# Transformer block with attention, recurrent mixers and product-key expert retrieval

A Trainium2 kernel in raw Bass, and a series of changes to it. Each change is traced through the code, then its result is given.

The kernel places every buffer by hand and orders the engines with named semaphores; weight tiles stream through a ring of four slots. A first part works in buffers from the stack `one`, and two further layers, with recurrent mixers, attention and an expert step, use buffers from the stack `two`. In the expert step the tensor engine scores each query half against 128 keys, and the vector engine picks 16 per side and then 16 of the 256 pairs for each of eight heads. GpSimd gathers the chosen rows into the four-slot rings `downs` and `ups`; the vector engine takes dot products, the scalar engine applies the gelu and builds diagonal matrices, and the tensor engine accumulates the weighted `ups` rows in PSUM. The counts `down_loaded`, `dots_done`, `gelu_ready`, `coef_ready`, `diag_ready`, `up_loaded` and `ups_used` order this exchange.

## The inputs

The reference program's inputs, by name, type and shape:

~~~text
x: float32 [1, 256, 1024]
c: float32 [1, 1024]
w_ada: float32 [1, 1024, 9216]
b_ada: float32 [1, 9216]
ffn1_pre_g: float32 [1, 1024]
ffn1_post_g: float32 [1, 1024]
ffn1_w_gate: float32 [1, 1024, 2816]
ffn1_w_up: float32 [1, 1024, 2816]
ffn1_w_down: float32 [1, 2816, 1024]
mix_pre_g: float32 [1, 1024]
mix_post_g: float32 [1, 1024]
w_in: float32 [1, 1024, 3144]
rel_bias: float32 [32, 8]
lru_conv_w: float32 [1, 4, 512]
lru_conv_b: float32 [1, 512]
lru_w_a: float32 [1, 8, 64, 64]
lru_b_a: float32 [1, 512]
lru_w_i: float32 [1, 8, 64, 64]
lru_b_i: float32 [1, 512]
lru_lambda: float32 [1, 512]
attn_out_g: float32 [1, 512]
lru_out_g: float32 [1, 512]
w_out: float32 [1, 1024, 1024]
ffn2_pre_g: float32 [1, 1024]
ffn2_post_g: float32 [1, 1024]
ffn2_w_gate: float32 [1, 1024, 2816]
ffn2_w_up: float32 [1, 1024, 2816]
ffn2_w_down: float32 [1, 2816, 1024]
attn_norm_w_2: float32 [2, 1024]
w_in_2: float32 [2, 1024, 3462]
hgrn_lower_bounds_2: float32 [2, 256]
hgrn_norm_w_2: float32 [2, 64]
q_norm_w_2: float32 [2, 64]
k_norm_w_2: float32 [2, 64]
rel_bias_2: float32 [32, 6]
ssm_conv_w_2: float32 [2, 4, 896]
ssm_conv_b_2: float32 [2, 896]
ssm_dt_bias_2: float32 [2, 6]
ssm_a_log_2: float32 [2, 6]
ssm_d_2: float32 [2, 6]
ssm_norm_w_2: float32 [2, 384]
w_out_2: float32 [2, 1024, 1024]
ffn_norm_w_2: float32 [2, 1024]
peer_w_query_2: float32 [2, 1024, 1024]
peer_sub_keys_2: float32 [2, 2, 128, 64]
peer_down_2: float32 [2, 16384, 1024]
peer_up_2: float32 [2, 16384, 1024]
~~~

## The kernel

This version passes the check below. Parts that the changes do not touch are left out, as marked.

~~~python
from contextlib import ExitStack
import numpy as np
import concourse.bass as bass
from concourse import mybir
F32 = mybir.dt.float32
U32 = mybir.dt.uint32
ALU = mybir.AluOpType
ACT = mybir.ActivationFunctionType
AX = mybir.AxisListType
P = 128
S = 256
TB = S // P
D = 1024
KC = D // P
EPS = 1e-6
TILE = 2048
SLOTS = 4
BANK = 512
NEG = -1e30
D_FF = 2816
FT = D_FF // P
N_MOD = 9
HEADS = 8
DH = 64
D_ATTN = 512
TOPK = 64
ABSENT, TAKEN = -3.0e38, -3.3e38
LAYERS = 2
A2 = 6
M2 = 6
EXPERT_HEADS = 8
NKEYS = 128
K16 = 16
PICKS = EXPERT_HEADS * K16
RING = 4
STREAM = [("ada", 36), ("gu1", FT), ("dn1", FT // 2), ("in1", 11), ("v1", 2), ("out1", 4), ("gu2", FT), ("dn2", FT // 2)]
for _l in range(LAYERS):
    STREAM += [(f"in_{_l}", 10), (f"tok_{_l}", 4), (f"out_{_l}", 4), (f"query_{_l}", 4)]
FIRST, TILES = {}, 0
# ... lines 40 to 42 left out
G_Q, G_K, G_QI, G_KI, G_X, G_G = 0, 4, 8, 12, 13, 17
G_HQ, G_HF, G_HI, G_AQ, G_AK, G_XBC = 0, 2, 4, 6, 9, 12
def columns(spec):
    at, out = 0, {}
    for name, n in spec:
        out[name] = at
        at += n
    return out, at
# ... lines 51 to 53 left out
SMALL2 = [("attn_norm", 8), ("ffn_norm", 8), ("mix_g", 8), ("qn", 1), ("kn", 1), ("conv_w", 28), ("conv_b", 7),
          ("dt_b", 6), ("a_log", 6), ("d", 6), ("w_dt", 48), ("keys", 128)]
C1, W1 = columns(SMALL1)
C2, W2 = columns(SMALL2)
CONST = [("ident", P), ("ones", P), ("blk64", P), ("half", 2), ("t5", BANK), ("dil", BANK), ("chunk", TB * S),
         ("tri", TB * S), ("trineg", TB * S), ("iota", K16), ("eps", 1)]
CC, WC = columns(CONST)
def program(nc, wts, small1, small2, consts, x_in, lb_in, normrow, down, up, out):
    ctx = ExitStack()
    with ctx:
        def sb(name, shape, dt=F32, stack=ctx):
            return stack.enter_context(nc.sbuf_tensor(name, shape, dt))
        def sem(name):
            return ctx.enter_context(nc.semaphore(name))
        cst = sb("cst", [P, WC])
        x = sb("x", [P, TB, D])
        xn = sb("xn", [P, TB, D])
        hT = sb("hT", [P, KC, S])
        ring = sb("ring", [P, SLOTS, TILE])
        bias_d0 = sb("bias_d0", [P, A2, P])
        bias_d1 = sb("bias_d1", [P, A2, S])
        stat = sb("stat", [P, 64])
        lgt = sb("lgt", [P, 2, S])
        prb = sb("prb", [P, 2, S])
        prT = sb("prT", [P, 2, S])
        nmax = sb("nmax", [P, 2])
        sums = sb("sums", [P, 16 + 12 * LAYERS])
        rsum = sb("rsum", [P, 8])
        T = ctx.enter_context(nc.psum_tensor("T", [P, 4, BANK], F32))
        Y = ctx.enter_context(nc.psum_tensor("Y", [P, 4, BANK], F32))
        strip_t5 = nc.dram_tensor("strip_t5", (P, HEADS * BANK), F32, kind="Internal").ap()
        strip_dil = nc.dram_tensor("strip_dil", (P, A2 * BANK), F32, kind="Internal").ap()
        def C(name, n=None, rows=P):
            w = dict(CONST)[name]
            return cst[0:rows, CC[name]:CC[name] + (w if n is None else n)]
        ident = C("ident")
        names = """tiles_used x_loaded smalls_loaded consts_loaded x_ready squares_done normed transposed hT_by_vector
            hT_by_scalar y_squares c_act ada_sums post_cols rows_summed rows_ready strips_summed strips_copied
            strips_stored bias_loaded gate_silu act_ready proj_copied v_summed v_copied idx_logits idx_relu idx_added
            mask_ready bias_masked logits_ready max_ready exp_ready probs_T probs_copied values_summed attn_scaled
            attn_squares attn_normed attn_T attn_by_scalar lru_exp_lam lru_conv lru_gates lru_gates_sig lru_rate lru_decay
            lru_mult_in lru_mult lru_root squares_summed y_summed attn_summed head_sums head_roots qk_roots lru_gelu lru_out lru_sq lru_sumsq lru_merged
            chain_v smalls2_loaded layer_small tok_copied forget_sig forget_ready bc_ready d_ready
            state_ready prod_ready hgrn_summed o_squares hg_silu hgrn_ready qk_squares qk_sums qk_normed xbc_conv xbc_silu
            dt_exp dt_ready cum_ready xs_T xs_ready decay_in decay_exp score_ready w_ready ssm_summed z_silu ssm_y ssm_sq
            mix_ready mixT_ready q_copied scores_ready s_copied topk_ready gate_exp idx_ready index_staged gather_starts coef_in
            coef_ready diag_ready ups_used dots_done gelu_ready norm_row_loaded out_stored""".split()
        m = {n: sem(n) for n in names}
        tile_loaded = [sem(f"tile_loaded{i}") for i in range(SLOTS)]
        down_loaded = [sem(f"down_loaded{i}") for i in range(RING)]
        up_loaded = [sem(f"up_loaded{i}") for i in range(RING)]
        one = ExitStack()
        s1 = sb("s1", [P, W1], stack=one)
        actT = sb("actT", [P, FT, S], stack=one)
        rows = sb("rows", [P, 3, D], stack=one)
        bias_t0 = sb("bias_t0", [P, HEADS, P], stack=one)
        bias_t1 = sb("bias_t1", [P, HEADS, S], stack=one)
        masked = sb("masked", [P, HEADS, S], stack=one)
# ... lines 112 to 135 left out
        dts = sb("dts", [P, 128], stack=two)
        downs = sb("downs", [P, RING, D], stack=two)
        ups = sb("ups", [P, RING, D], stack=two)
        htok = tok
        topi = sb("topi", [P, 2, 256], U32, stack=two)
        topf = scr2[:, 6144:8192].rearrange("p (a n) -> p a n", a=8)
        idx = sb("idx", [P, TB, PICKS], U32, stack=two)
        gate = sb("gate", [P, TB, PICKS], stack=two)
        dots = sb("dots", [P, RING], stack=two)
        slot_idx = sb("slot_idx", [P, RING], U32, stack=two)
        coef = sb("coef", [P, 2, RING], stack=two)
        diag = sb("diag", [P, RING, P], stack=two)
        two.close()
        def o1(name, a=0, n=1, rows=P):
            return s1[0:rows, C1[name] + a:C1[name] + a + n]
        def o2(l, name, a=0, n=1, rows=P):
            return s2[0:rows, l, C2[name] + a:C2[name] + a + n]
        class Chain:
            def __init__(self, eng, counter):
                self.eng, self.counter, self.n = eng, counter, 0
            def __call__(self, ins):
                self.n += 1
                ins.then_inc(self.counter, 1)
                self.eng.wait_ge(self.counter, self.n)
        def scoreb(g, s):
            return (Y[:, 3, 0:256] if s == 0 else Y[:, 3, 256:384]) if g == 0 else (T[:, 3, 0:256] if s == 0 else T[:, 3, 256:384])
        def head_norm(v, V, blocks, tmp, heads, width, n):
            for tb, o in enumerate(blocks):
                V(v.tensor_tensor(tmp, o, o, ALU.mult))
                V(v.tensor_reduce(stat[:, 28 + tb * heads:28 + (tb + 1) * heads], tmp, AX.X, ALU.add))
            v.sem_inc(m["head_sums"], 1)
            v.wait_ge(m["head_roots"], n)
            V(v.reciprocal(stat[:, 28:28 + TB * heads], stat[:, 28:28 + TB * heads]))
            for tb, o in enumerate(blocks):
                r = stat[:, 28 + tb * heads:28 + (tb + 1) * heads]
                V(v.tensor_tensor(o, o, r.unsqueeze(2).to_broadcast([P, heads, width]), ALU.mult))
        def attention_scalar(act, u0, heads, tb):
            n = P * (tb + 1)
            def probs(u):
                act.wait_ge(m["max_ready"], u + 1)
                if u >= 2:
                    act.wait_ge(m["probs_T"], u - 1)
                act.activation(prb[:, u % 2, 0:n], lgt[:, u % 2, 0:n], ACT.Exp, bias=nmax[:, u % 2:u % 2 + 1],
                               accum_out=sums[:, u:u + 1]).then_inc(m["exp_ready"], 1)
            def turned(u):
                act.wait_ge(m["probs_T"], u + 1)
                if u >= 2:
                    act.wait_ge(m["values_summed"], u - 1)
                act.copy(prT[:, u % 2, 0:n], T[:, 2 + u % 2, 0:n]).then_inc(m["probs_copied"], 1)
# ... lines 185 to 189 left out
        def attention_tensor(pe, u0, heads, tb, src, gq, gk, values):
            n = P * (tb + 1)
            def logits(h):
                u = u0 + h
                if u >= 2:
                    pe.wait_ge(m["max_ready"], u - 1)
                r = slice(DH * (h % 2), DH * (h % 2) + DH)
                pe.matmul(T[:, u % 2, 0:n], src[r, gq + h // 2, tb * P:(tb + 1) * P], src[r, gk + h // 2, 0:n],
                          start=True, stop=True).then_inc(m["logits_ready"], 1)
            logits(0)
            for h in range(heads):
# ... lines 201 to 213 left out
                last.then_inc(m["values_summed"], 1)
        def attention_vector(v, V, u0, heads, tb, bias, scale, dst):
            n = P * (tb + 1)
            for h in range(heads):
                u = u0 + h
                v.wait_ge(m["logits_ready"], u + 1)
                if u >= 2:
                    v.wait_ge(m["exp_ready"], u - 1)
                V(v.scalar_tensor_tensor(lgt[:, u % 2, 0:n], T[:, u % 2, 0:n], scale, bias(h, n), ALU.mult, ALU.add))
                v.tensor_reduce(nmax[:, u % 2:u % 2 + 1], lgt[:, u % 2, 0:n], AX.X, ALU.max, negate=True)\
                    .then_inc(m["max_ready"], 1)
            v.wait_ge(m["values_summed"], u0 + heads)
# ... lines 226 to 229 left out
        def pool_layer(pool, l):
            def product(j, it, first):
                k = it * 2 + j
                pool.wait_ge(m["state_ready"], k + (64 * l + 1))
                if not first:
                    pool.wait_ge(m["hgrn_summed"], k + (64 * l - 1))
                pool.tensor_tensor(scr2[:, 4096 + j * 512:4096 + (j + 1) * 512], scr2[:, 2048 + j * 512:2048 + (j + 1) * 512],
                                   pT[:, G_HQ:G_HQ + 2, :].rearrange("p a n -> p (a n)"), ALU.mult)\
                    .then_inc(m["prod_ready"], 1)
            for j in range(2):
                product(j, 0, True)
            with pool.Fori(1, 32) as it:
                for j in range(2):
                    product(j, it, False)
            for tb in range(TB):
                g = PICKS * (TB * l + tb)
                pool.wait_ge(m["idx_ready"], TB * l + tb + 1)
                def gather(j, it, first):
                    n = it * RING + j
                    if g or not first:
                        pool.wait_ge(m["dots_done"], n + (g - RING + 1))
                        pool.wait_ge(m["ups_used"], n + (g - RING + 1))
                    pool.tensor_copy(slot_idx[:, j:j + 1], idx[:, tb, n:n + 1] if first else idx[:, tb, bass.ds(n, 1)])\
                        .then_inc(m["index_staged"], 1)
                    pool.wait_ge(m["index_staged"], n + (g + 1))
                    pool.sem_inc(m["gather_starts"], 1)
                    for dst, table, loaded in ((downs, down, down_loaded), (ups, up, up_loaded)):
                        pool.indirect_dma_start(dst[:, j, :], None, table.rearrange("l e d -> (l e) d"),
                                                bass.IndirectOffsetOnAxis(slot_idx[:, j:j + 1], 0),
                                                element_offset=l * NKEYS * NKEYS * D).then_inc(loaded[j], 16)
                for j in range(RING):
                    gather(j, 0, True)
                with pool.Fori(1, PICKS // RING) as it:
                    for j in range(RING):
                        gather(j, it, False)
        def scalar_layer(act, l, squares, evacuate, root):
            act.wait_ge(m["x_ready"], 3 + 2 * l)
            act.dma_start(wrow[:, :], normrow[l:l + 1, :].to_broadcast([P, D])).then_inc(m["norm_row_loaded"], 16)
# ... lines 268 to 288 left out
            act.wait_ge(m["dt_exp"], 3 * l + 1)
            act.activation(dts[:, 12:24], dts[:, 0:12], ACT.Exp, scale=-1.0)
            act.activation(dts[:, 24:30], o2(l, "a_log", 0, 6), ACT.Exp).then_inc(m["dt_exp"], 1)
            act.wait_ge(m["hgrn_summed"], 64 * (l + 1))
# ... lines 293 to 320 left out
            for t in range(4):
                act.wait_ge(m["tiles_used"], FIRST[f"query_{l}"] + t + 1)
                act.copy(pT[:, 2 * t:2 * t + 2, :], T[:, t % 4, :].rearrange("p (a n) -> p a n", a=2))\
                    .then_inc(m["q_copied"], 1)
            for tb in range(TB):
                act.wait_ge(m["scores_ready"], TB * l + tb + 1)
                if tb:
                    act.wait_ge(m["topk_ready"], TB * l + tb)
                bank = T if tb == 0 else Y
                act.copy(scr2[:, 0:2048], bank[:, :, :].rearrange("p a n -> p (a n)")).then_inc(m["s_copied"], 1)
                act.wait_ge(m["topk_ready"], TB * l + tb + 1)
                act.activation(topf[:, 6, 0:128], topf[:, 5, 0:128], ACT.Exp).then_inc(m["gate_exp"], 1)
            for tb in range(TB):
                g = PICKS * (TB * l + tb)
                g4 = g // RING
                with act.Fori(0, PICKS // RING) as it:
                    act.wait_ge(m["dots_done"], it * RING + (g + RING))
                    act.activation(coef[:, 0, :], dots[:, :], ACT.Gelu_apprx_tanh)\
                        .then_inc(m["gelu_ready"], 1)
                    act.wait_ge(m["coef_ready"], it + (g4 + 1))
                    act.wait_ge(m["ups_used"], it * RING + g)
                    for j in range(RING):
                        act.activation(diag[:, j, :], ident, ACT.Copy, scale=coef[:, 1, j:j + 1])\
                            .then_inc(m["diag_ready"], 1)
        def tensor_layer(pe, l, tile, chain, channel_tile, token_tiles, turn, hT_ready, input_of):
            input_of(3 + 3 * l, 3 + 2 * l)
            for t in range(10):
                w = tile(FIRST[f"in_{l}"] + t)
                if t >= 4:
                    pe.wait_ge(m["proj_copied"], 11 + 10 * l + t - 3)
                channel_tile(w, t % 4, 2 if t < 9 else 1).then_inc(m["tiles_used"], 1)
            token_tiles(f"tok_{l}", 4, hT)
            pe.wait_ge(m["proj_copied"], 11 + 10 * (l + 1))
            for tb in range(TB):
                last = chain(T[:, 0, 8 * tb:8 * tb + 6],
                             [(hT[:, k, tb * P:(tb + 1) * P], o2(l, "w_dt", 6 * k, 6)) for k in range(KC)])
            last.then_inc(m["dt_ready"], 1)
            pe.wait_ge(m["dt_exp"], 3 * l + 1)
            pe.wait_ge(m["tok_copied"], TB * (l + 1))
            def spread(v):
                if v >= 4:
                    pe.wait_ge(m["d_ready"], 64 * l + v - 3)
                for r0 in (0, DH):
                    one_of = cst[r0:r0 + DH, CC["ident"] + r0 + v:CC["ident"] + r0 + v + 1].to_broadcast([DH, DH])
                    last = pe.matmul(T[r0:r0 + DH, v % 4, :], one_of,
                                     pT[r0:r0 + DH, G_HI:G_HI + 2, :].rearrange("p a n -> p (a n)"), start=True, stop=True)
                last.then_inc(m["bc_ready"], 1)
            def summed(v):
                pe.wait_ge(m["prod_ready"], 64 * l + v + 1)
                for pt in range(2):
                    for tb in range(TB):
                        a = tb * 256 + pt * P + v
                        last = pe.matmul(Y[:, 3, a:a + DH + 1:DH],
                                         scr2[:, 4096 + (v % 2) * 512 + pt * S + tb * P:4096 + (v % 2) * 512 + pt * S + (tb + 1) * P],
                                         C("half"), start=True, stop=True)
                last.then_inc(m["hgrn_summed"], 1)
            for v in range(64):
# ... lines 378 to 385 left out
            for b, (a, e) in enumerate(chain_):
                last = pe.matmul(T[:, b, :], C("blk64"), scr2[:, a:e], start=True, stop=True)
            last.then_inc(m["qk_sums"], 1)
            pe.wait_ge(m["qk_normed"], l + 1)
# ... lines 390 to 408 left out
            for g in range(2):
                for s in range(TB):
                    last = pe.matmul(scoreb(g, s), pT[:, G_XBC + 3 + g, s * P:(s + 1) * P], pT[:, G_XBC + 5 + g, s * P:S],
                                     start=True, stop=True)
            last.then_inc(m["score_ready"], 1)
            pe.wait_ge(m["xs_ready"], TB * (l + 1))
            for u in range(12):
# ... lines 416 to 418 left out
                for tb in range(s, TB):
                    last = pe.matmul(Y[:, tb, h * DH:(h + 1) * DH], scr2[:, w0 + (tb - s) * P:w0 + (tb - s + 1) * P],
                                     xdt[:, s, h * DH:(h + 1) * DH], start=s == 0, stop=s == tb, skip_group_check=True)
                last.then_inc(m["ssm_summed"], 1)
            pe.wait_ge(m["mix_ready"], l + 1)
            turn(4 + 3 * l, mix)
            hT_ready(4 + 3 * l)
            token_tiles(f"out_{l}", 4, hT)
            input_of(5 + 3 * l, 4 + 2 * l)
            for t in range(4):
                w = tile(FIRST[f"query_{l}"] + t)
                channel_tile(w, t % 4).then_inc(m["tiles_used"], 1)
            pe.wait_ge(m["q_copied"], 4 * (l + 1))
            for tb in range(TB):
                bank = T if tb == 0 else Y
                for h in range(EXPERT_HEADS):
                    for c in range(2):
                        r = slice(DH * c, DH * c + DH)
                        last = pe.matmul(bank[:, 2 * c + h // 4, (h % 4) * P:(h % 4 + 1) * P],
                                         pT[r, h, tb * P:(tb + 1) * P], o2(l, "keys", 0, P)[r, :], start=True, stop=True)
                last.then_inc(m["scores_ready"], 1)
            pe.wait_ge(m["s_copied"], TB * (l + 1))
            for tb in range(TB):
                g = PICKS * (TB * l + tb)
                def pick(j, it, start, stop):
                    pe.wait_ge(up_loaded[j], it * 16 + (16 * (g // RING) + 16))
                    pe.wait_ge(m["diag_ready"], it * RING + (g + j + 1))
                    for half in range(2):
                        last = pe.matmul(Y[:, 2 * tb + half, :], diag[:, j, :], ups[:, j, half * BANK:(half + 1) * BANK],
                                         start=start, stop=stop, skip_group_check=True)
                    last.then_inc(m["ups_used"], 1)
                last_it = PICKS // RING - 1
                for j in range(RING):
                    pick(j, 0, j == 0, False)
                with pe.Fori(1, last_it) as it:
                    for j in range(RING):
                        pick(j, it, False, False)
                for j in range(RING):
                    pick(j, last_it, False, j == RING - 1)
        def vector_layer(v, V, l, evacuate, normalize, log1p):
            flat = lambda a: a.rearrange("p a n -> p (a n)")
# ... lines 460 to 471 left out
            for tb in range(TB):
                V(v.scalar_tensor_tensor(dts[:, 60 + 6 * tb:66 + 6 * tb], dt[:, 6 * tb:6 * tb + 6], -1.0, dts[:, 24:30],
                                         ALU.mult, ALU.mult))
            v.sem_inc(m["cum_ready"], 1)
            v.sem_inc(m["dt_exp"], 1)
            v.wait_ge(m["forget_sig"], l + 1)
            fg, key = scr2[:, 0:512], scr2[:, 512:1024]
# ... lines 479 to 487 left out
            V(v.tensor_scalar(flat(pT[:, G_HQ:G_HQ + 2, :]), flat(pT[:, G_HQ:G_HQ + 2, :]), DH ** -0.5, None, ALU.mult))
            def state(j, it, first):
                k = it * 4 + j
                d, st = scr2[:, 1024 + (j % 2) * 512:1536 + (j % 2) * 512], scr2[:, 2048 + (j % 2) * 512:2560 + (j % 2) * 512]
                v.wait_ge(m["bc_ready"], k + (64 * l + 1))
                v.tensor_tensor(d, key, T[:, j, :], ALU.mult).then_inc(m["d_ready"], 1)
                v.wait_ge(m["d_ready"], k + (64 * l + 1))
                if not first or j >= 2:
                    v.wait_ge(m["prod_ready"], k + (64 * l - 1))
                v.tensor_tensor_scan(st, fg, d, 0.0, ALU.mult, ALU.add).then_inc(m["state_ready"], 1)
            for j in range(4):
                state(j, 0, True)
            with v.Fori(1, 16) as it:
                for j in range(4):
                    state(j, it, False)
# ... lines 503 to 528 left out
            for tb in range(TB):
                V(v.tensor_tensor(xdt[:, tb, :].rearrange("p (h d) -> p h d", h=M2), xs_tok[:, tb, :].rearrange("p (h d) -> p h d", h=M2),
                                  dt[:, 6 * tb:6 * tb + 6].unsqueeze(2).to_broadcast([P, M2, DH]), ALU.mult))
            v.sem_inc(m["w_ready"], 1)
            v.wait_ge(m["cum_ready"], 2 * l + 2)
            ncum = dts[:, 108:120]
# ... lines 535 to 537 left out
            def decay(u):
                h, s = u // 2, u % 2
                n = P * (2 - s)
                v.scalar_tensor_tensor(scr2[:, 2048 + s * 256:2048 + s * 256 + n], T[:, h // 2, (h % 2) * S + s * P:(h % 2 + 1) * S],
                                       ncum[:, 6 * s + h:6 * s + h + 1], cst[:, CC["trineg"] + s * S + s * P:CC["trineg"] + (s + 1) * S],
                                       ALU.add, ALU.add).then_inc(m["decay_in"], 1)
# ... lines 544 to 564 left out
            head_norm(v, V, [mix[:, tb, 640:1024].rearrange("p (h d) -> p h d", h=2) for tb in range(TB)],
                      scr2[:, 3456:3840].rearrange("p (h d) -> p h d", h=2), 2, 192, 2 * l + 2)
            v.sem_inc(m["mix_ready"], 1)
            evacuate(4 + 3 * l, lambda c: o2(l, "mix_g", c), None)
            v.wait_ge(m["tiles_used"], FIRST[f"out_{l}"] + 4)
# ... lines 570 to 577 left out
            for tb in range(TB):
                V(v.tensor_tensor(htok[:, tb, :], xn[:, tb, :], wrow[:, :], ALU.mult))
            for tb in range(TB):
                v.wait_ge(m["s_copied"], TB * l + tb + 1)
                best, besti, tmp = topf[:, 0, :], topi[:, 0, :], topf[:, 1, :]
                for r in range(16):
                    row = scr2[:, r * P:(r + 1) * P]
                    for half in range(2):
                        V(v.max(best[:, r * 16 + 8 * half:r * 16 + 8 * half + 8], row))
                        V(v.max_index(besti[:, r * 16 + 8 * half:r * 16 + 8 * half + 8], best[:, r * 16 + 8 * half:r * 16 + 8 * half + 8], row))
                        if half == 0:
                            V(v.match_replace(row, best[:, r * 16:r * 16 + 8], row, TAKEN))
                V(v.tensor_copy(topf[:, 2, :], besti))
                sides = best.rearrange("p (c h k) -> p h c k", h=8, c=2)
                cand = scr2[:, 2048:4096]
                V(v.tensor_tensor(cand.rearrange("p (h i j) -> p h i j", h=8, i=16),
                                  sides[:, :, 0, :].unsqueeze(3).to_broadcast([P, 8, 16, 16]),
                                  sides[:, :, 1, :].unsqueeze(2).to_broadcast([P, 8, 16, 16]), ALU.add))
                tv, tp = topf[:, 3, 0:128], topi[:, 1, 0:128]
                for h in range(8):
                    row = cand[:, h * 256:(h + 1) * 256]
                    for half in range(2):
                        a = h * 16 + 8 * half
                        V(v.max(tv[:, a:a + 8], row))
                        V(v.max_index(tp[:, a:a + 8], tv[:, a:a + 8], row))
                        if half == 0:
                            V(v.match_replace(row, tv[:, a:a + 8], row, TAKEN))
                tv3 = tv.rearrange("p (h k) -> p h k", h=8)
                v.tensor_tensor(topf[:, 5, 0:128].rearrange("p (h k) -> p h k", h=8), tv3,
                                tv3[:, :, 0:1].to_broadcast([P, 8, 16]), ALU.subtract).then_inc(m["topk_ready"], 1)
                V(v.tensor_scalar(topi[:, 1, 128:256], tp, 4, None, ALU.logical_shift_right))
                V(v.tensor_copy(topf[:, 4, 0:128], topi[:, 1, 128:256]))
                V(v.tensor_scalar(topi[:, 1, 128:256], tp, 15, None, ALU.bitwise_and))
                V(v.tensor_copy(topf[:, 4, 128:256], topi[:, 1, 128:256]))
                keys = topf[:, 2, :].rearrange("p (c h k) -> p h c k", h=8, c=2)
                hot = scr2[:, 4096:6144].rearrange("p (a i) -> p a i", i=16)
                hot4 = scr2[:, 4096:6144].rearrange("p (h k i) -> p h k i", h=8, k=16)
                for c in range(2):
                    V(v.tensor_tensor(hot, topf[:, 4, 128 * c:128 * c + 128].unsqueeze(2).to_broadcast([P, 128, 16]),
                                      C("iota").unsqueeze(1).to_broadcast([P, 128, 16]), ALU.is_equal))
                    V(v.tensor_tensor(hot4, hot4, keys[:, :, c, :].unsqueeze(2).to_broadcast([P, 8, 16, 16]), ALU.mult))
                    V(v.tensor_reduce(topf[:, 7, 128 * c:128 * c + 128], hot, AX.X, ALU.add))
                V(v.scalar_tensor_tensor(topf[:, 7, 0:128], topf[:, 7, 0:128], float(NKEYS), topf[:, 7, 128:256],
                                         ALU.mult, ALU.add))
                v.tensor_copy(idx[:, tb, :], topf[:, 7, 0:128]).then_inc(m["idx_ready"], 1)
                v.wait_ge(m["gate_exp"], TB * l + tb + 1)
                e3 = topf[:, 6, 0:128].rearrange("p (h k) -> p h k", h=8)
                V(v.tensor_reduce(stat[:, 48:56], e3, AX.X, ALU.add))
                V(v.reciprocal(stat[:, 48:56], stat[:, 48:56]))
                V(v.tensor_tensor(gate[:, tb, :].rearrange("p (h k) -> p h k", h=8), e3,
                                  stat[:, 48:56].unsqueeze(2).to_broadcast([P, 8, 16]), ALU.mult))
            for tb in range(TB):
                g = PICKS * (TB * l + tb)
                def dot(it):
                    for j in range(RING):
                        v.wait_ge(down_loaded[j], it * 16 + (16 * (g // RING) + 16))
                        v.tensor_tensor_reduce(out=downs[:, j, :], in0=downs[:, j, :], in1=htok[:, tb, :], scale=1.0,
                                               scalar=0.0, op0=ALU.mult, op1=ALU.add,
                                               accum_out=dots[:, j:j + 1]).then_inc(m["dots_done"], 1)
                def weigh(it):
                    v.wait_ge(m["gelu_ready"], it + (g // RING + 1))
                    v.tensor_tensor(coef[:, 1, :], coef[:, 0, :], gate[:, tb, bass.ds(it * RING, RING)], ALU.mult)\
                        .then_inc(m["coef_ready"], 1)
                with v.Fori(0, PICKS // RING) as it:
                    dot(it)
                    weigh(it)
            v.wait_ge(m["ups_used"], PICKS * TB * (l + 1))
            for tb in range(TB):
                last = v.tensor_tensor(x[:, tb, :], x[:, tb, :], flat(Y[:, 2 * tb:2 * tb + 2, :]), ALU.add)
# ... lines 647 to 650 left out
        def _(sp):
            def load(j, n, it):
                sp.dma_start(ring[:, j, :], wts[bass.ds(n, 1)].rearrange("a p n -> (a p) n") if it is not None
                             else wts[n]).then_inc(tile_loaded[j], 16)
            for j in range(SLOTS):
                load(j, j, None)
            with sp.Fori(1, TILES // SLOTS) as it:
                for j in range(SLOTS):
                    sp.wait_ge(m["tiles_used"], it * SLOTS + (j - SLOTS + 1))
# ... lines 660 to 667 left out
        @block.gpsimd
        def _(pool):
            for tb in range(TB):
                n = P * (tb + 1)
                pool.wait_ge(m["mask_ready"], tb + 1)
                pool.wait_ge(m["bias_loaded"], 64)
                if tb:
                    pool.wait_ge(m["max_ready"], HEADS)
                b = bias_t1 if tb else bias_t0
                pool.tensor_tensor(masked[:, :, 0:n], b[:, :, 0:n], scr1[:, 512:512 + n].unsqueeze(1)
                                   .to_broadcast([P, HEADS, n]), ALU.add).then_inc(m["bias_masked"], 1)
            for l in range(LAYERS):
                pool_layer(pool, l)
        @block.scalar
        def _(act):
# ... lines 683 to 706 left out
            def root(dst, src, width, done):
                act.activation(dst, src, ACT.Sqrt, bias=C("eps"), scale=1.0 / width).then_inc(m[done], 1)
            def squares(i, src):
                a = 2 * (i % 2)
                for tb in range(TB):
                    act.activation(xn[:, tb, :], src(tb), ACT.Square, accum_out=stat[:, a + tb:a + tb + 1])\
                        .then_inc(m["squares_summed"], 1)
                act.wait_ge(m["squares_summed"], TB * (i + 1))
                root(stat[:, 16 + a:16 + a + TB], stat[:, a:a + TB], D, "squares_done")
            def evacuate(i, scale, shift, skip=False):
                for b in (2, 3):
                    act.wait_ge(m["transposed"], 4 * i + b + 1)
                    for c in (2 * b, 2 * b + 1):
                        last = act.activation(hT[:, c, :], T[:, b, (c % 2) * S:(c % 2 + 1) * S], ACT.Identity,
                                              bias=shift(c) if shift else 0.0, scale=scale(c))
                last.then_inc(m["hT_by_scalar"], 1)
            def prenorm(norm, i, scale, shift):
                act.wait_ge(m["x_ready"], norm) if norm else act.wait_ge(m["x_loaded"], 16)
                squares(norm, lambda tb: x[:, tb, :])
                evacuate(i, scale, shift)
            def postnorm(i):
                name, n = (("dn1", FT // 2), ("out1", 4), ("dn2", FT // 2))[i]
                act.wait_ge(m["tiles_used"], FIRST[name] + n)
                for tb in range(TB):
                    act.activation(xn[:, tb, :], Y[:, 2 * tb:2 * tb + 2, :].rearrange("p a n -> p (a n)"), ACT.Square,
                                   accum_out=stat[:, 4 + tb:5 + tb]).then_inc(m["y_summed"], 1)
                act.wait_ge(m["y_summed"], TB * (i + 1))
                root(stat[:, 20:22], stat[:, 4:6], D, "y_squares")
            def ffn(f, name):
                g = FT * f
                n0 = FIRST[name]
                def tile(j, it, first):
                    k = it * 4 + j
                    act.wait_ge(m["tiles_used"], k + (n0 + 1))
                    if not first:
                        act.wait_ge(m["act_ready"], k + (g - 3))
                    act.activation(silu[:, j, :], T[:, j, 0:S], ACT.Silu).then_inc(m["gate_silu"], 1)
# ... lines 744 to 764 left out
            act.activation(widx[:, :, :], Y[:, 2, 0:16].rearrange("p (a n) -> p a n", a=TB), ACT.Copy,
                           scale=float(HEADS) ** -0.5).then_inc(m["v_copied"], 1)
            for tb in range(TB):
                n = P * (tb + 1)
# ... lines 769 to 787 left out
            act.wait_ge(m["lru_exp_lam"], 1)
            act.activation(lam[:, 1, :], lam[:, 0, :], ACT.Exp, scale=-1.0).then_inc(m["lru_exp_lam"], 1)
            for c in range(4):
                act.wait_ge(m["lru_gates"], c + 1)
# ... lines 792 to 797 left out
            for c in range(4):
                act.activation(scr1[:, 3072 + c * S:3072 + (c + 1) * S], scr1[:, 1024 + c * S:1024 + (c + 1) * S], ACT.Exp,
                               scale=lam[:, 6, c:c + 1]).then_inc(m["lru_decay"], 1)
            for c in range(4):
                act.activation(scr1[:, 4096 + c * S:4096 + (c + 1) * S], scr1[:, 1024 + c * S:1024 + (c + 1) * S], ACT.Tanh,
                               scale=lam[:, 7, c:c + 1]).then_inc(m["lru_decay"], 1)
            act.activation(scr1[:, 5120:6144], actT[:, G_G:G_G + 4, :].rearrange("p a n -> p (a n)"),
                           ACT.Gelu_apprx_tanh).then_inc(m["lru_gelu"], 1)
            act.wait_ge(m["lru_mult_in"], 1)
            act.activation(scr1[:, 4096:5120], scr1[:, 4096:5120], ACT.Sqrt).then_inc(m["lru_mult"], 1)
# ... lines 808 to 822 left out
        def _(pe):
            def tile(n, it=None, k=0):
                pe.wait_ge(tile_loaded[n % SLOTS], 16 * (n // SLOTS + 1) if it is None
                           else it * 16 + 16 * (n // SLOTS + 1))
                return ring[:, n % SLOTS, :]
            def chain(outp, pairs):
                for i, (a, b) in enumerate(pairs):
                    last = pe.matmul(outp, a, b, start=i == 0, stop=i == len(pairs) - 1)
                return last
            def channel_tile(w, bank, groups=2):
                for g in range(groups):
                    last = chain(T[:, bank, g * S:(g + 1) * S],
                                 [(w[:, k * 256 + g * P:k * 256 + (g + 1) * P], hT[:, k, :]) for k in range(KC)])
                return last
# ... lines 837 to 847 left out
            def turn(i, src):
                for c in range(KC):
                    for tb in range(TB):
                        last = pe.transpose(T[:, c // 2, (c % 2) * S + tb * P:(c % 2) * S + (tb + 1) * P],
                                            src[:, tb, c * P:(c + 1) * P], ident)
                    if c % 2:
                        last.then_inc(m["transposed"], 1)
            def hT_ready(i):
                pe.wait_ge(m["hT_by_vector"], i + 1)
                pe.wait_ge(m["hT_by_scalar"], i + 1)
            def ffn(f, gu, dn):
                n0, g = FIRST[gu], FT * f
                def step(j, it, first):
                    w = tile(n0 + j, None if first else it)
                    if not first:
                        pe.wait_ge(m["act_ready"], it * 4 + (g + j - 3))
                    channel_tile(w, j).then_inc(m["tiles_used"], 1)
# ... lines 865 to 875 left out
            for base, heads, rel, rows_, hot in ((0, HEADS, "rel", 32, "t5"), (HEADS, A2, "rel2", 33, "dil")):
                for h in range(heads):
                    if base:
                        pe.wait_ge(m["strips_copied"], HEADS)
                    pe.matmul((T if h < 4 else Y)[:, h % 4, :], o1(rel, h, 1, rows_).to_broadcast([rows_, P]),
                              C(hot, rows=rows_), start=True, stop=True).then_inc(m["strips_summed"], 1)
            pe.wait_ge(m["strips_copied"], HEADS + A2)
            pe.wait_ge(m["c_act"], 1)
# ... lines 884 to 897 left out
            def input_of(i, norm):
                pe.wait_ge(m["normed"], TB * (norm + 1))
                turn(i, xn)
                hT_ready(i)
# ... lines 902 to 921 left out
            for tb in range(TB):
# ... lines 923 to 925 left out
                for h in range(HEADS):
# ... lines 927 to 930 left out
                    pe.matmul(T[:, u % 2, 0:n], actT[r, G_QI + h // 2, tb * P:(tb + 1) * P], actT[r, G_KI, 0:n],
                              start=True, stop=True).then_inc(m["idx_logits"], 1)
                pe.wait_ge(m["idx_relu"], HEADS * (tb + 1))
                if tb == 0:
# ... lines 935 to 963 left out
        def _(v):
            V = Chain(v, m["chain_v"])
            def evacuate(i, scale, shift):
                for b in (0, 1):
                    v.wait_ge(m["transposed"], 4 * i + b + 1)
                    for c in (2 * b, 2 * b + 1):
                        src = T[:, b, (c % 2) * S:(c % 2 + 1) * S]
                        if shift:
                            last = v.tensor_scalar(hT[:, c, :], src, scale(c), shift(c), ALU.mult, ALU.add)
                        else:
                            last = v.tensor_scalar(hT[:, c, :], src, scale(c), None, ALU.mult)
                last.then_inc(m["hT_by_vector"], 1)
            def normalize(norm):
                v.wait_ge(m["squares_done"], norm + 1)
                a = 16 + 2 * (norm % 2)
                V(v.reciprocal(stat[:, a:a + TB], stat[:, a:a + TB]))
                for tb in range(TB):
                    v.tensor_scalar(xn[:, tb, :], x[:, tb, :], stat[:, a + tb:a + tb + 1], None, ALU.mult)\
                        .then_inc(m["normed"], 1)
            def postnorm(i):
                v.wait_ge(m["y_squares"], i + 1)
                V(v.reciprocal(stat[:, 20:22], stat[:, 20:22]))
                for tb in range(TB):
                    V(v.scalar_tensor_tensor(xn[:, tb, :], Y[:, 2 * tb:2 * tb + 2, :].rearrange("p a n -> p (a n)"),
                                             stat[:, 20 + tb:21 + tb], rows[:, i, :], ALU.mult, ALU.mult))
                    last = v.tensor_tensor(x[:, tb, :], x[:, tb, :], xn[:, tb, :], ALU.add)
                last.then_inc(m["x_ready"], 1)
            def ffn(f):
                g = FT * f
                def tile(j, it):
                    k = it * 4 + j
                    v.wait_ge(m["gate_silu"], k + (g + 1))
                    dst = actT[:, k, :] if isinstance(it, int) else actT[:, bass.ds(k, 1), :].rearrange("p a n -> p (a n)")
                    v.tensor_tensor(dst, silu[:, j, :], T[:, j, S:2 * S], ALU.mult).then_inc(m["act_ready"], 1)
                with v.Fori(0, FT // 4) as it:
                    for j in range(4):
                        tile(j, it)
                for j in range(FT % 4):
                    tile(j, FT // 4)
# ... lines 1003 to 1108 left out
def buckets_t5(rel):
    nb = 16
    n = np.abs(rel)
    large = 8 + (np.log(np.maximum(n, 1).astype(np.float32) / np.float32(8)) / np.float32(np.log(128 / 8)) * np.float32(8)).astype(np.int32)
    return np.where(rel > 0, nb, 0) + np.where(n < 8, n, np.minimum(large, nb - 1))
def buckets_dilated(dist):
    d = np.maximum(dist, 1).astype(np.float32)
    large = 16 + (np.log(d / 16) / np.log(2048 / 16) * 16).astype(np.int32)
    return np.where(dist < 16, dist, np.minimum(large, 31)).astype(np.int32)
def constants():
    c = np.zeros((P, WC), np.float32)
    def put(name, a):
        c[0:a.shape[0], CC[name]:CC[name] + a.shape[1]] = a
# ... lines 1122 to 1141 left out
    put("iota", np.tile(np.arange(K16), (P, 1)))
    put("eps", np.full((P, 1), EPS))
    return c
def channel_tiles(w):
    n = w.shape[1] // 256
    return w.reshape(KC, P, n, 256).transpose(2, 1, 0, 3).reshape(n, P, TILE)
def token_tiles_of(w):
    return w.reshape(-1, 2, P, D).transpose(0, 2, 1, 3).reshape(-1, P, TILE)
def gate_up(g, u):
    both = np.stack([g.reshape(KC, P, FT, P), u.reshape(KC, P, FT, P)], axis=3)
    return both.transpose(2, 1, 0, 3, 4).reshape(FT, P, TILE)
def col(v):
    return v.reshape(-1, P).T
def kernel(**inputs):
# ... lines 1156 to 1191 left out
    for l in range(LAYERS):
        small2.append(np.concatenate(
            [col(a["attn_norm_w_2"][l]), col(a["ffn_norm_w_2"][l]), col(np.concatenate(
                [np.tile(a["hgrn_norm_w_2"][l], 4), np.ones(384, np.float32), a["ssm_norm_w_2"][l]])),
             col(np.tile(a["q_norm_w_2"][l], 2)), col(np.tile(a["k_norm_w_2"][l], 2)),
# ... lines 1197 to 1207 left out
    args = [nc.dram_tensor(f"{k}_in", v.shape, F32, kind="ExternalInput").ap() for k, v in arrays.items()]
    args.append(nc.dram_tensor("out", (1, S, D), F32, kind="ExternalOutput").ap())
# ... lines 1210 to 1212 left out
~~~

## The check

Each version is built for the chip and then run in the instruction-level simulator with its race detector on. The run must end, and the outputs must be finite and agree with the reference within bounds. A version can fail by a data race (a PSUM bank conflict among them), a semaphore race, a deadlock, NaN or inf, wrong values, a read of memory that it has not written, or a refusal by the build. The simulator fills memory that was never written with NaN and refuses most reads of bytes that still belong to an earlier tile.

## Change 1, to the kernel above

~~~diff
--- before.py
+++ after.py
@@ -434,7 +434,7 @@
                 for h in range(EXPERT_HEADS):
                     for c in range(2):
                         r = slice(DH * c, DH * c + DH)
-                        last = pe.matmul(bank[:, 2 * c + h // 4, (h % 4) * P:(h % 4 + 1) * P],
+                        last = pe.matmul(bank[:, h // 2, (h % 2) * S + c * P:(h % 2) * S + (c + 1) * P],
                                          pT[r, h, tb * P:(tb + 1) * P], o2(l, "keys", 0, P)[r, :], start=True, stop=True)
                 last.then_inc(m["scores_ready"], 1)
             pe.wait_ge(m["s_copied"], TB * (l + 1))
@@ -588,7 +588,7 @@
                         if half == 0:
                             V(v.match_replace(row, best[:, r * 16:r * 16 + 8], row, TAKEN))
                 V(v.tensor_copy(topf[:, 2, :], besti))
-                sides = best.rearrange("p (c h k) -> p h c k", h=8, c=2)
+                sides = best.rearrange("p (h c k) -> p h c k", h=8, c=2)
                 cand = scr2[:, 2048:4096]
                 V(v.tensor_tensor(cand.rearrange("p (h i j) -> p h i j", h=8, i=16),
                                   sides[:, :, 0, :].unsqueeze(3).to_broadcast([P, 8, 16, 16]),
@@ -609,7 +609,7 @@
                 V(v.tensor_copy(topf[:, 4, 0:128], topi[:, 1, 128:256]))
                 V(v.tensor_scalar(topi[:, 1, 128:256], tp, 15, None, ALU.bitwise_and))
                 V(v.tensor_copy(topf[:, 4, 128:256], topi[:, 1, 128:256]))
-                keys = topf[:, 2, :].rearrange("p (c h k) -> p h c k", h=8, c=2)
+                keys = topf[:, 2, :].rearrange("p (h c k) -> p h c k", h=8, c=2)
                 hot = scr2[:, 4096:6144].rearrange("p (a i) -> p a i", i=16)
                 hot4 = scr2[:, 4096:6144].rearrange("p (h k i) -> p h k i", h=8, k=16)
                 for c in range(2):
@@ -631,7 +631,7 @@
                 def dot(it):
                     for j in range(RING):
                         v.wait_ge(down_loaded[j], it * 16 + (16 * (g // RING) + 16))
-                        v.tensor_tensor_reduce(out=downs[:, j, :], in0=downs[:, j, :], in1=htok[:, tb, :], scale=1.0,
+                        v.tensor_tensor_reduce(out=xn[:, 0, :], in0=downs[:, j, :], in1=htok[:, tb, :], scale=1.0,
                                                scalar=0.0, op0=ALU.mult, op1=ALU.add,
                                                accum_out=dots[:, j:j + 1]).then_inc(m["dots_done"], 1)
                 def weigh(it):
~~~

The change places the two key-side scores of each head next to each other in the score banks, reorders the `sides` and `keys` views to match, and sends the elementwise output of `dot` to `xn[:, 0, :]`. Two things are to be checked: whether both sides of a head can share one PSUM bank and arrive as `sides` and `keys` read them, and whether successive writes of `xn[:, 0, :]` are ordered.

In the score loop, `r = slice(DH * c, DH * c + DH)` takes the stationary operand `pT[r, h, tb * P:(tb + 1) * P]` from partitions 0-63 for c = 0 and 64-127 for c = 1, which are two row tiles of the array. The new output starts at column `(h % 2) * S + c * P` of bank `h // 2`. Copied flat into `scr2`, side c of head h begins at 256h + 128c, which the `(h c k)` views read correctly.

For h = 0, however, both matmuls write bank 0, columns 0-127 and 128-255, on all 128 partitions. No wait stands between them; `scores_ready` is raised only by the last of 16. The Trainium skill's PSUM page says that different row tiles may not write one bank and quadrant together and that software must order them. At 128 columns a chip raises a collision error.

The four dots of a turn also write `xn[:, 0, :]` with no wait for one another. That fault comes later, because dots need gathers, gathers need `idx_ready`, and that needs these scores.

Verdict: it fails with a data race.

Result: the version failed with a data race.

~~~text
PsumBankConflict: PSUM bank conflict (core 0): PE WRITE(T) and the earlier PE WRITE(T) both use PSUM bank 0, partitions 0-31, and nothing orders them: the earlier instruction is PE instruction #2705 and engine PE is only synchronized with PE instructions through #2704. PSUM collision: two Tensor Engine matmuls from different row tiles (stationary operands at SBUF partitions 0 and 64, tiling mode 64x128) write the same PSUM bank quadrant (partitions 0-127 and 0-127) without ordering. The PE array runs different row tiles of one tiling mode concurrently; on trn2 this is NRT error 1004 (PSUM_COLLISION) at 4 or more fp32 columns per matmul and silently wrong sums at 1-2 columns. Order the two with a semaphore wait, or put them on different banks. (neuron-cc's scheduler fences such pairs, in a pass concourse does not run; Tile serializes the accesses to each PSUM bank.)
[cut]
~~~

## Change 2, to the kernel above

~~~diff
--- before.py
+++ after.py
@@ -631,7 +631,7 @@
                 def dot(it):
                     for j in range(RING):
                         v.wait_ge(down_loaded[j], it * 16 + (16 * (g // RING) + 16))
-                        v.tensor_tensor_reduce(out=downs[:, j, :], in0=downs[:, j, :], in1=htok[:, tb, :], scale=1.0,
+                        v.tensor_tensor_reduce(out=xn[:, 0, :], in0=downs[:, j, :], in1=htok[:, tb, :], scale=1.0,
                                                scalar=0.0, op0=ALU.mult, op1=ALU.add,
                                                accum_out=dots[:, j:j + 1]).then_inc(m["dots_done"], 1)
                 def weigh(it):
~~~

The change sends the elementwise output of `tensor_tensor_reduce` in `dot` to `xn[:, 0, :]` for every `j`, where it had gone back into `downs[:, j, :]`. Two things are to be checked: whether each write of `xn[:, 0, :]` is ordered after the one before it, and whether `xn[:, 0, :]` holds nothing that another instruction still has to read while the dots run.

Each turn of `dot` issues four `tensor_tensor_reduce` instructions, and all four now write the same 1024 columns of `xn[:, 0, :]`. Inside `dot` the vector engine waits only for `down_loaded[j]` before dot j. In the first turn, with `g` 0, the gather for j = 1 skips its `dots_done` wait, so `down_loaded[1]` reaching 16 says nothing about dot 0. In later turns that gather waits for `n + (g - RING + 1)`, which covers the previous turn's dot of the same j. Each dot raises `dots_done`, but the vector engine does not wait for it between dots. The write for j = 1 is therefore unordered behind the write for j = 0, a data race.

The earlier contents of `xn[:, 0, :]` are finished with: the `htok` products go through `V`, which waits for each, and the transposes of `input_of` precede the scores, `idx_ready` and the gathers.

The sums leave through `accum_out` into four separate columns of `dots`, so a chip would still compute the right dots. What is broken is the check's rule on unordered writes.

Verdict: it fails with a data race.

Result: the version failed with a data race.

~~~text
RaceCondition: Single-core race (core 0)
WRITE(xn) without proper synchronization with prior op WRITE(xn) which is DVE instruction #801, but this WRITE is only synchronized with DVE instructions through #800.
Prior Instruction I-7285 : DVE TENSOR_TENSOR_REDUCE wait:S[down_loaded0]>=R[DVE_tmp_7282] out=[dt.float32@xn_set:[[2048, 128], [1, 1024]], dt.float32@dots_set:[[4, 128], [1, 1]]] in=[dt.float32@downs_set:[[4096, 128], [1, 1024]], dt.float32@tok_set:[[2048, 128], [1, 1024]], 0, 1] isa_opcode=174 verify=True op_name=TENSOR_TENSOR_REDUCE rd1_en=True subdim=0 shape=CustomDveShape.TTSS imm2=0.0 row=1 perf_max=0 stateful=False 
[cut]
~~~

## Change 3, to the kernel above

~~~diff
--- before.py
+++ after.py
@@ -333,15 +333,18 @@
             for tb in range(TB):
                 g = PICKS * (TB * l + tb)
                 g4 = g // RING
-                with act.Fori(0, PICKS // RING) as it:
+                def weights(it, first):
                     act.wait_ge(m["dots_done"], it * RING + (g + RING))
-                    act.activation(coef[:, 0, :], dots[:, :], ACT.Gelu_apprx_tanh)\
-                        .then_inc(m["gelu_ready"], 1)
+                    act.activation(coef[:, 0, :], dots[:, :], ACT.Gelu_apprx_tanh).then_inc(m["gelu_ready"], 1)
                     act.wait_ge(m["coef_ready"], it + (g4 + 1))
-                    act.wait_ge(m["ups_used"], it * RING + g)
+                    if g or not first:
+                        act.wait_ge(m["ups_used"], it * RING + g)
                     for j in range(RING):
                         act.activation(diag[:, j, :], ident, ACT.Copy, scale=coef[:, 1, j:j + 1])\
                             .then_inc(m["diag_ready"], 1)
+                weights(0, True)
+                with act.Fori(1, PICKS // RING) as it:
+                    weights(it, False)
         def tensor_layer(pe, l, tile, chain, channel_tile, token_tiles, turn, hT_ready, input_of):
             input_of(3 + 3 * l, 3 + 2 * l)
             for t in range(10):
~~~

The change moves the body of the scalar engine's gelu and `diag` loop into `weights`, runs its first iteration outside the `Fori`, and omits that iteration's `ups_used` wait when `g` is 0. Two things are to be checked: whether no earlier read of `diag` is outstanding where the wait is omitted, and whether the peeled call and the `Fori` from 1 keep every semaphore count unchanged.

`diag[:, j, :]` is written by the scalar engine and read by `pick`, which raises `ups_used` once per j after its two matmuls. The wait before the writes asks for `it * RING + g`, every pick of all earlier turns. It is omitted only when `first` is true and `g` is 0, which is l = 0, tb = 0, turn 0. There the target is 0, no pick has run, and a wait for 0 holds nothing back. For the other three blocks `g` is 128, 256 or 384, so the peeled call keeps the wait for that many picks.

The peeled call passes `it` as 0: it waits for `dots_done` at `g + RING` and `coef_ready` at `g4 + 1`, the values of turn 0. `act.Fori(1, PICKS // RING)` then runs turns 1 to 31, making 32 in all. Each turn raises `gelu_ready` by 1 and `diag_ready` by 4, giving 32 and 128 per block. Those are the totals that `weigh`, with `it + (g // RING + 1)`, and `pick`, with `it * RING + (g + j + 1)`, count to.

Verdict: it passes the check.

Result: the version passed the check.
